# A change to a kernel

A Trainium2 kernel in raw Bass. Each change is traced through the code before it is run; then its result is given, and at the end why.

## The inputs

From the reference program:

~~~python
D_MODEL = 1024
BATCH = 1
SEQ = 512
DEPTH = 1
DEC_BATCH = 8
DEC_SEQ = 4
PAST_LEN = 2048
PAGE_SIZE = 128
ATT_HEADS = 8
ATT_KV_HEADS = 2
ATT_HEAD_DIM = 64
ATT_GROUP = ATT_HEADS // ATT_KV_HEADS
WINDOW = 128
ROPE_THETA = 10000.0
DN_HEADS = 4
DN_HEAD_DIM = 128
CONV_WIDTH = 4
DN_CHUNK = 64
MEM_LEN = 256
X_HEADS = 4
X_HEAD_DIM = D_MODEL // X_HEADS
N_KEYS = 128
N_EXPERTS = N_KEYS * N_KEYS
PEER_HEADS = 8
PEER_QDIM = 256
PEER_TOPK = 16
PEER_BLOCK = 128
LN_EPS = 1e-5
RMS_EPS = 1e-6
NEG_INF = -1e30
DEEPNORM_ALPHA = (2 * DEPTH) ** 0.25
DEEPNORM_BETA = (8 * DEPTH) ** -0.25
ATT_Q = ATT_HEADS * ATT_HEAD_DIM
ATT_KV = ATT_KV_HEADS * ATT_HEAD_DIM
DN_W = DN_HEADS * DN_HEAD_DIM
MIX_WIDTH = ATT_Q + DN_W
CONV_CH = 3 * DN_W
IN_SIZES = (ATT_Q, ATT_KV, ATT_KV, CONV_CH, DN_HEADS, DN_HEADS, DN_W)
IN_SPLITS = tuple(int(s) for s in np.cumsum(IN_SIZES)[:-1])
kernel_name = 'hymba_swa_gdn_peer_step'
~~~

The reference program's inputs, by name, type and shape:

~~~text
x_prompt: float32 [1, 512, 1024]
x_sample: float32 [8, 4, 1024]
cache_swa_k: float32 [1, 8, 128, 2, 64]
cache_swa_v: float32 [1, 8, 128, 2, 64]
state_dn: float32 [1, 8, 4, 128, 128]
state_dn_conv: float32 [1, 8, 3, 1536]
cache_mem_k: float32 [1, 8, 256, 4, 256]
cache_mem_v: float32 [1, 8, 256, 4, 256]
mem_prompt: float32 [1, 256, 1024]
w_in: float32 [1, 1024, 2824]
w_conv: float32 [1, 4, 1536]
dn_a_log: float32 [1, 4]
dn_dt_bias: float32 [1, 4]
dn_norm_g: float32 [1, 128]
attn_sinks: float32 [1, 8]
w_o: float32 [1, 1024, 1024]
ln1_g: float32 [1, 1024]
ln1_b: float32 [1, 1024]
w_cq: float32 [1, 1024, 1024]
w_ck: float32 [1, 1024, 1024]
w_cv: float32 [1, 1024, 1024]
w_co: float32 [1, 1024, 1024]
ln2_g: float32 [1, 1024]
ln2_b: float32 [1, 1024]
w_pq: float32 [1, 1024, 8, 256]
peer_keys1: float32 [1, 128, 128]
peer_keys2: float32 [1, 128, 128]
peer_u: float32 [1, 16384, 1024]
peer_v: float32 [1, 16384, 1024]
ln3_g: float32 [1, 1024]
ln3_b: float32 [1, 1024]
~~~

## The kernel

This version passes the check below. Parts that the changes do not touch are left out, as marked.

~~~python
from contextlib import ExitStack
import concourse.bass as bass
from concourse import mybir
F32 = mybir.dt.float32
F32R = mybir.dt.float32r
U32 = mybir.dt.uint32
ALU = mybir.AluOpType
ACT = mybir.ActivationFunctionType
AX = mybir.AxisListType.X
P = 128
D = 1024
KD = D // P
SEQ = 512
NB, NL = 8, 4
SAMP = NB * NL
TOK = SEQ + SAMP
HALF = TOK // 2
NT = 5
ROWS = [P, P, P, P, SAMP]
ALPHA = 2.0 ** 0.25
HD = 64
DNH, DK = 4, 128
MEM = 256
XH = 4
NK = 128
# ... lines 26 to 29 left out
CONV = 1536
CCH = CONV // P
# ... lines 32 to 38 left out
K_ID = _cols(P)
# ... lines 40 to 48 left out
K_IOTA = _cols(NK)
K_COS = _cols(NT * 32)
K_SIN = _cols(NT * 32)
K_HEAD = _cols(P)
K_SEL = _cols(SAMP)
K_N = _at
ARENA = 53200
A_CST = 0
A_X = A_CST + K_N
A_XT = A_X + NT * D
A_FREE = A_XT + KD * TOK
# ... lines 60 to 94 left out
class Steps:
    def __init__(self, sem):
        self.sem, self.n = sem, 0
# ... lines 98 to 100 left out
    def __call__(self, ins):
        self.n += 1
        ins.then_inc(self.sem, 1)
        self.eng.wait_ge(self.sem, self.n)
def words(c, at, *shape, rows=P):
    n = 1
    for s in shape:
        n *= s
    start = max(x for x in c.tensors if x <= at)
    v = c.tensors[start][0:rows, at - start:at - start + n]
    return shaped(v, *shape)
# ... lines 112 to 116 left out
def cst(c, at, n, rows=P):
# ... lines 118 to 120 left out
def bank(c, i, n=512, rows=P):
    return c.ps[0:rows, 512 * i:512 * i + n]
def tile_cols(n):
    return slice(P * n, P * n + ROWS[n])
A_HA = A_FREE
A_HD = A_HA + NT * 768
A_SIL = A_HD + NT * 520
# ... lines 128 to 134 left out
def projection_plan():
    plan = [("x", None, n, h) for n in range(NT) for h in range(2)] + [("state", None)]
# ... lines 137 to 143 left out
def phase_project(c):
# ... lines 145 to 147 left out
    ha = words(c, A_HA, NT, 768)
# ... lines 149 to 156 left out
    ident = cst(c, K_ID, P)
    plan = projection_plan()
    first, last = {}, {}
    for g, item in enumerate(plan):
        first.setdefault(item[1], g)
        last[item[1]] = g
    conv_group = {item[2]: g for g, item in enumerate(plan) if item[0] == "conv" and item[3] == 1}
    state_group = next(g for g, item in enumerate(plan) if item[0] == "state")
    consts_in, x_in, state_in = c.sem("consts_in"), [c.sem(f"x_in{n}") for n in range(NT)], c.sem("conv_state_in")
    piece_in = [c.sem(f"w_in_piece{s}") for s in range(4)]
    group_done, evacuated = c.sem("proj_group_done"), c.sem("proj_evacuated")
    pads, conv_done, sil_done = c.sem("conv_pads_set"), c.sem("conv_chunk_done"), c.sem("conv_silu_done")
    with nc.Block(no_gpsimd_drain=True) as block:
        @block.sync
        def _(sp):
            sp.dma_start(cst(c, 0, K_N), d.consts).then_inc(consts_in, 16)
            for n in range(NT):
                src = d.x_prompt[0, P * n:P * n + P] if n < 4 else d.x_sample.rearrange("b l d -> (b l) d")
                sp.dma_start(xa[0:ROWS[n], n], src).then_inc(x_in[n], 16)
            sp.dma_start(cs[0:24], d.state_dn_conv[0].rearrange("b j c -> (b j) c")).then_inc(state_in, 16)
            sp.dma_start(cs[24:28], d.w_conv[0]).then_inc(state_in, 16)
            for p, (c0, w) in enumerate(PIECES):
                if p >= 4:
                    sp.wait_ge(group_done, last[p - 4] + 1)
                src = d.w_in[0].rearrange("(k p) c -> p k c", p=P)[:, :, c0:c0 + w]
                sp.dma_start(ring[:, p % 4, :, 0:w], src).then_inc(piece_in[p % 4], 16)
        @block.tensor
        def _(pe):
            pe.wait_ge(consts_in, 16)
            for g, item in enumerate(plan):
                if g >= 8:
                    pe.wait_ge(evacuated, g - 7)
                kind, p = item[0], item[1]
# ... lines 190 to 193 left out
                if kind == "x":
# ... lines 195 to 198 left out
                    for j in range(4):
                        k = 4 * h + j
                        ins = pe.transpose(bank(c, g % 8)[:, r * j:r * j + r], xa[0:r, n, P * k:P * k + P], ident[0:r, 0:r])
                elif kind == "state":
                    pe.wait_ge(state_in, 32)
                    for j in range(CCH):
                        ins = pe.transpose(bank(c, g % 8)[:, 28 * j:28 * j + 28], cs[:, P * j:P * j + P], ident[0:28, 0:28])
                elif kind == "conv":
# ... lines 207 to 218 left out
        def _(act):
# ... lines 220 to 222 left out
            for g, item in enumerate(plan):
                act.wait_ge(group_done, g + 1)
                kind = item[0]
                src = bank(c, g % 8)
                if kind == "x":
                    n, h = item[2:]
                    r = ROWS[n]
                    ins = act.copy(xt[:, 4 * h:4 * h + 4, tile_cols(n)], src[:, 0:4 * r].rearrange("p (k t) -> p k t", k=4))
                elif kind == "state":
                    ins = act.copy(cw[:], src[:, 0:CCH * 28].rearrange("p (c j) -> p c j", j=28))
                elif kind == "conv":
                    ch, h = item[2:]
                    if h == 0:
                        ins = act.copy(hc[:, ch, 3:3 + HALF], src[:, 0:HALF])
                    else:
                        act.copy(hc[:, ch, 3 + HALF:3 + SEQ], src[:, 0:SEQ - HALF])
                        ins = act.copy(hcs[:, ch, :, 3:7], src[:, SEQ - HALF:HALF].rearrange("p (b l) -> p b l", l=NL))
                else:
                    n, c0, w, what = item[2:]
                    dst = {"b": hd[:, n, 0:8], "z": hd[:, n, 8:520], "q": ha[:, n, 0:512], "kv": ha[:, n, 512:768]}[what]
                    if what in "bz" and n == 4:
                        act.wait_ge(pads, 1)
                    ins = act.copy(dst[0:ROWS[n]], src[0:ROWS[n], 0:w])
                ins.then_inc(evacuated, 1)
                if kind == "conv" and item[3] == 1 and item[2] >= 1:
                    silu(item[2] - 1)
            silu(CCH - 1)
        @block.vector
        def _(v):
# ... lines 252 to 256 left out
            for j in range(CCH):
                ins = v.tensor_copy(hcs[:, j, :, 0:3], cw[:, j, 0:24].rearrange("p (b j) -> p b j", j=3))
            step(ins)
            for ch in range(CCH):
                v.wait_ge(evacuated, conv_group[ch] + 1)
                yp = sil[:, ch, 0:SEQ]
                ys = sil[:, ch, SEQ:TOK].rearrange("p (b l) -> p b l", l=NL)
                for j in range(4):
                    w = cw[:, ch, 24 + j:25 + j]
                    if j == 0:
                        v.tensor_scalar(yp, hc[:, ch, 0:SEQ], w, None, ALU.mult)
                        ins = v.tensor_scalar(ys, hcs[:, ch, :, 0:NL], w, None, ALU.mult)
                    else:
                        v.scalar_tensor_tensor(yp, hc[:, ch, j:j + SEQ], w, yp, ALU.mult, ALU.add)
                        ins = v.scalar_tensor_tensor(ys, hcs[:, ch, :, j:j + NL], w, ys, ALU.mult, ALU.add)
# ... lines 272 to 277 left out
A_CT = A_SIL + CCH * TOK + CCH * 27
# ... lines 279 to 282 left out
A_SM = A_QT + 5 * TOK
A_PT = A_SM + 2 * 1024
A_KC = A_PT + 1024
A_VC = A_KC + NB * P
A_KCT = A_VC + NB * P
A_QM = A_KCT + NB * P
# ... lines 289 to 295 stand in the diff
    sil = words(c, A_SIL, CCH, TOK)
    newc = words(c, A_NEWC, CCH, 27)
    ct = words(c, A_CT, NT, CONV)
    mix = words(c, A_MIX, NT, D)
    mixt = words(c, A_XT, KD, TOK)
    qr = words(c, A_QR, NT, 640)
    qt = words(c, A_QT, 5, TOK)
    sm = words(c, A_SM, 2, 4, 2 * P)
    pt = words(c, A_PT, 8, P)
    kc, vc, kct, qm = (words(c, a, NB, P) for a in (A_KC, A_VC, A_KCT, A_QM))
    nco = words(c, A_NCO, CONV, rows=27)
    rt = words(c, A_RT, 4, 10, 32)
    sink = words(c, A_SW1, 8)
    sink_rows = words(c, A_SW1 + 8, 2)
# ... lines 310 to 315 stand in the diff
    newc_out = c.sem("new_conv_rows_ready")
    scored, masked, expd, ptd, pt_out, av_done, av_out = (
        c.sem(x) for x in ("scores_done", "scores_masked", "exp_done", "probs_turned", "probs_turned_out", "window_av_done",
                           "window_av_out"))
    masked_s = c.sem("sample_scores_masked")
    stored = c.sem("window_stored")
    units = [(n, kv) for n in range(4) for kv in range(2)]
    turns = [("new", q) for q in range(3)] + [("conv", n, q) for n in range(NT) for q in range(3)]
    turns += [(w, n) for n in range(NT) for w in ("q", "k")] + [("cache", h) for h in range(2)]
    turn_no = {t: i for i, t in enumerate(turns)}
# ... lines 326 to 331 stand in the diff
                             allow_slow_non_contiguous=True).then_inc(sink_in, 16)
            sp.dma_start(kc[:], d.cache_swa_k[0].rearrange("b w h d -> w b (h d)")).then_inc(cache_in, 16)
            sp.dma_start(vc[:], d.cache_swa_v[0].rearrange("b w h d -> w b (h d)")).then_inc(cache_in, 16)
            sp.wait_ge(turned_out, 3)
            sp.dma_start(d.dn_conv_prompt[0, 0], nco[0:3]).then_inc(stored, 16)
            sp.dma_start(d.dn_conv_sample[0].rearrange("b j c -> (b j) c"), nco[3:27]).then_inc(stored, 16)
            sp.wait_ge(rotated, NT)
            flat = "b w h d -> b w (h d)"
            sp.dma_start(d.swa_k_prompt[0, 0].rearrange("w h d -> w (h d)"), qr[:, 3, 512:640]).then_inc(stored, 16)
            sp.dma_start(d.swa_v_prompt[0, 0].rearrange("w h d -> w (h d)"), ha[:, 3, 640:768]).then_inc(stored, 16)
            for b in range(NB):
                sp.dma_start(d.swa_k_sample[0].rearrange(flat)[b, P - NL:P], qr[NL * b:NL * b + NL, 4, 512:640]).then_inc(stored, 16)
                sp.dma_start(d.swa_v_sample[0].rearrange(flat)[b, P - NL:P], ha[NL * b:NL * b + NL, 4, 640:768]).then_inc(stored, 16)
# ... lines 345 to 353 stand in the diff
                o = bank(c, i % 4)
                if t[0] == "new":
                    for j in range(4):
                        ins = pe.transpose(o[0:27, P * j:P * j + P], newc[:, 4 * t[1] + j], ident)
                elif t[0] == "conv":
                    _, n, q = t
                    for j in range(4):
                        ins = pe.transpose(o[0:ROWS[n], P * j:P * j + P], sil[:, 4 * q + j, tile_cols(n)], ident)
                elif t[0] in "qk":
                    n, r = t[1], ROWS[t[1]]
                    pe.wait_ge(rotated, n + 1)
                    for j in range(4 if t[0] == "q" else 1):
                        c0 = P * j + (512 if t[0] == "k" else 0)
                        ins = pe.transpose(o[:, r * j:r * j + r], qr[0:r, n, c0:c0 + P], ident[0:r, 0:r])
                else:
                    pe.wait_ge(cache_in, 32)
# ... lines 370 to 375 stand in the diff
                    pe.wait_ge(masked, u - 1)
                hp = slice(HD * kv, HD * kv + HD)
                for j in range(4):
                    lo = 0 if n else P
# ... lines 380 to 383 left out
            def turn_probs(u):
# ... lines 385 to 389 left out
                for h in halves:
                    for j in range(4):
                        ins = pe.transpose(bank(c, 4 + h)[:, P * j:P * j + P], sm[:, u % 2, j, P * h:P * h + P], ident)
                ins.then_inc(ptd, 1)
            def values(u):
# ... lines 395 to 416 stand in the diff
                hp = slice(HD * kv, HD * kv + HD)
                o = bank(c, kv)
                for b in range(NB):
# ... lines 420 to 438 stand in the diff
                ins.then_inc(av_done, 1)
        @block.scalar
        def _(act):
            for i, t in enumerate(turns):
                act.wait_ge(turned, i + 1)
                o = bank(c, i % 4)
                if t[0] == "new":
                    ins = act.copy(nco[:, 512 * t[1]:512 * t[1] + 512], o[0:27])
                elif t[0] == "conv":
                    r = ROWS[t[1]]
                    ins = act.copy(ct[0:r, t[1], 512 * t[2]:512 * t[2] + 512], o[0:r])
                elif t[0] == "q":
                    r = ROWS[t[1]]
                    ins = act.copy(qt[:, 0:4, tile_cols(t[1])], o[:, 0:4 * r].rearrange("p (j t) -> p j t", j=4))
                elif t[0] == "k":
                    ins = act.copy(qt[:, 4, tile_cols(t[1])], o[:, 0:ROWS[t[1]]])
# ... lines 455 to 460 stand in the diff
                act.activation(dsk[:, u % 4], dsk[:, u % 4], ACT.Exp)
                for j in range(4):
                    ins = act.activation(sm[:, u % 2, j, lo:], sm[:, u % 2, j, lo:], ACT.Exp, bias=nmx[:, u % 4, j:j + 1],
                                         accum_out=ssum[:, u % 4, j:j + 1])
                ins.then_inc(expd, 1)
            def keep_probs(u):
                act.wait_ge(ptd, u + 1)
                for h in ((0, 1) if units[u][0] else (1,)):
                    ins = act.copy(pt[:, 4 * h:4 * h + 4], bank(c, 4 + h).rearrange("p (j q) -> p j q", j=4))
                ins.then_inc(pt_out, 1)
            for u in range(len(units) + 1):
                if u < len(units):
# ... lines 473 to 492 stand in the diff
            step = c.dve_step.on(v)
            for n in range(NT):
                r = ROWS[n]
                h = ha[0:r, n, 0:640].rearrange("p (h s d) -> p s h d", s=2, d=32)
# ... lines 497 to 512 left out
            def mask(u):
# ... lines 514 to 518 left out
                for i in range(2):
                    s = bank(c, 2 * (u % 2) + i).rearrange("p (j w) -> p j w", j=2)[:, :, lo:]
                    m = over(cst(c, K_SWA + lo, 2 * P - lo), 1, [P, 2, 2 * P - lo])
                    ins = v.scalar_tensor_tensor(sm[:, u % 2, 2 * i:2 * i + 2, lo:], s, HD ** -0.5, m, ALU.mult, ALU.add)
# ... lines 523 to 526 left out
                v.tensor_scalar(nmx[:, u % 4], mx[:, u % 4], -1.0, None, ALU.mult)
                v.tensor_tensor(dsk[:, u % 4], sk, mx[:, u % 4], ALU.subtract).then_inc(masked, 1)
            def divide(u):
                n, kv = units[u]
                v.wait_ge(expd, u + 1)
# ... lines 532 to 538 stand in the diff
            v.wait_ge(turned_out, len(turns))
            mask(0)
            mask(1)
            for u in range(nu):
                if u + 2 < nu:
                    mask(u + 2)
                divide(u)
            v.tensor_copy(qs.rearrange("p (j t) -> p j t", j=4), qt[:, 0:4, SEQ:TOK])
            v.tensor_tensor(qm[:].rearrange("p b (j t) -> p b j t", j=4), over(qt[:, 0:4, SEQ:TOK], 1, [P, NB, 4, SAMP]),
                            over(cst(c, K_BM, NB * SAMP).rearrange("p (b t) -> p b t", b=NB), 2, [P, NB, 4, SAMP]),
                            ALU.mult).then_inc(masked, 1)
            for kv in range(2):
                v.wait_ge(scored, nu + 1 + kv)
                v.wait_ge(ptd, nu)
                step(v.scalar_tensor_tensor(sm[:, kv, 0, 0:P + SAMP], bank(c, kv, P + SAMP), HD ** -0.5,
# ... lines 554 to 568 left out
A_S0 = A_SIL
# ... lines 570 to 573 left out
assert A_QE + 512 <= A_CT
# ... lines 575 to 579 left out
assert A_SM3 + 372 <= ARENA
def phase_delta(c):
# ... lines 582 to 590 left out
    def small(*shape):
# ... lines 592 to 595 left out
        assert at[0] <= ARENA
# ... lines 597 to 601 left out
    def unit(base, n, rows=P):
        r = ROWS[n]
        return words(c, base + 512 * n, 4, r, rows=rows)
    def mask(k_prompt, k_sample, n):
        return cst(c, k_prompt, P) if n < 4 else cst(c, k_sample, SAMP, SAMP)
    ident = cst(c, K_ID, P)
    s = c.sem
# ... lines 609 to 622 left out
    stored = s("delta_stored")
# ... lines 624 to 629 left out
    with nc.Block(no_gpsimd_drain=True) as block:
        @block.sync
        def _(sp):
# ... lines 633 to 637 left out
            sp.dma_start(d.dn_state_prompt[0, 0].rearrange("h k v -> k h v"), s_p).then_inc(stored, 16)
            sp.wait_ge(s_new, 8)
            sp.dma_start(d.dn_state_sample[0].rearrange("b h k v -> k (b h) v"), s_s[:].rearrange("p b h v -> p (b h) v")).then_inc(stored, 16)
            sp.wait_ge(stored, 32)
        @block.tensor
        def _(pe):
# ... lines 644 to 656 left out
            for n in range(NT):
# ... lines 658 to 663 left out
                for i, src in enumerate((ct[:, n, 0:512], ct[:, n, 512:1024], kb, qe)):
# ... lines 665 to 805 left out
        def _(v):
# ... lines 807 to 828 left out
            def rows(n, a, k, scale, out, heads=4):
                r = ROWS[n]
                src = ct[0:r, n, a:a + P * heads].rearrange("p (h k) -> p h k", h=heads)
# ... lines 832 to 837 left out
            for n in range(NT):
# ... lines 839 to 859 left out
                rows(n, 0, 0, eg, qe).then_inc(prepared, 1)
# ... lines 861 to 949 left out
        def _(pool):
            for n in range(NT):
                r = ROWS[n]
                for a in (A_T, A_TT):
                    ins = pool.tensor_copy(unit(a, n, r), over(ident[0:r, 0:r], 1, [r, 4, r]))
            ins.then_inc(units_set, 1)
            pool.wait_ge(beta_set, 1)
            def rows(n, a, scale, k, src=None):
                r = ROWS[n]
                o = ct[0:r, n, a:a + 512].rearrange("p (h k) -> p h k", h=4)
                return pool.tensor_tensor(o, o if src is None else src, over(scale[0:r, n, k:k + 4], 2, [r, 4, P]), ALU.mult)
            for n in range(NT):
                pool.wait_ge(prepared, n + 1)
                pool.wait_ge(turned3, n + 1)
                rows(n, 0, eg, 0, x1[0:ROWS[n], 0:512].rearrange("p (h k) -> p h k", h=4))
                rows(n, 512, eg, 4).then_inc(kg_set, 1)
            for n in range(NT):
                ins = rows(n, 1024, beta, 0)
# ... lines 968 to 979 left out
class LayerNorm:
    def __init__(self, c, name, gain_bias, at):
        self.c, self.xa, self.gb = c, words(c, A_X, NT, D), gain_bias
        self.stats, self.mean_var = words(c, at, NT, 12), words(c, at + NT * 12, NT, 2)
        self.gb_in, self.var_set, self.std_set, self.normed = (c.sem(name + x) for x in ("_gain_in", "_var_set", "_std_set", "_tile_done"))
# ... lines 985 to 988 left out
    def statistics(self, v, step, n):
        r = ROWS[n]
        st, mv = self.stats[0:r, n].rearrange("p (h s) -> p h s", h=2), self.mean_var[0:r, n]
# ... lines 992 to 994 left out
        step(v.bn_aggr(mv, self.stats[0:r, n]))
        v.tensor_scalar(mv[:, 1:2], mv[:, 1:2], LN_EPS, None, ALU.add).then_inc(self.var_set, 1)
    def root(self, act, n):
        r = ROWS[n]
        act.wait_ge(self.var_set, n + 1)
        mv = self.mean_var[0:r, n]
        act.activation(mv[:, 1:2], mv[:, 1:2], ACT.Sqrt).then_inc(self.std_set, 1)
    def finish(self, v, step, n):
        r = ROWS[n]
        x, mv = self.xa[0:r, n], self.mean_var[0:r, n]
        v.wait_ge(self.std_set, n + 1)
        step(v.reciprocal(mv[:, 1:2], mv[:, 1:2]))
        step(v.tensor_scalar(x, x, mv[:, 0:1], mv[:, 1:2], ALU.subtract, ALU.mult))
# ... lines 1008 to 1011 left out
def turn_x(pe, c, n, h, o):
    xa, ident, r = words(c, A_X, NT, D), cst(c, K_ID, P), ROWS[n]
    for j in range(4):
        k = 4 * h + j
        ins = pe.transpose(bank(c, o)[:, r * j:r * j + r], xa[0:r, n, P * k:P * k + P], ident[0:r, 0:r])
    return ins
def keep_turned_x(act, c, n, h, o):
    r = ROWS[n]
    return act.copy(words(c, A_XT, KD, TOK)[:, 4 * h:4 * h + 4, tile_cols(n)], bank(c, o, 4 * r).rearrange("p (k t) -> p k t", k=4))
L_G = A_FREE
R0 = L_G + 2 * D
R1, R2 = R0 + KD * D, R0 + 2 * KD * D
L_MEMT = R0 + 3 * KD * D
L_MEM = L_MEMT + KD * MEM
L_MKT = L_MEM + 2 * D
L_MV = L_MKT + KD * MEM
L_Q = L_MV + 2 * D
L_S = L_Q + KD * TOK
assert L_S + 1800 <= ARENA and R2 + KD * D > A_MIX
# ... lines 1031 to 1078 stand in the diff
                if g >= 8:
                    who = plan[g - 8][-1]
                    pe.wait_ge(by_act if who == "act" else by_dve, emptied(plan, g - 8, who))
                o = bank(c, g % 8)
                if kind == "mix":
                    r = ROWS[n]
# ... lines 1085 to 1110 stand in the diff
                else:
                    if h == 0:
                        pe.wait_ge(ln.normed, n + 1)
                    ins = turn_x(pe, c, n, h, g % 8)
                ins.then_inc(done, 1)
        @block.scalar
        def _(act):
            for g, (kind, n, h, who) in enumerate(plan):
                if who != "act":
                    if h:
                        ln.root(act, n)
                    continue
                act.wait_ge(done, g + 1)
                src = bank(c, g % 8)
                if kind == "mix":
# ... lines 1126 to 1136 stand in the diff
        @block.vector
        def _(v):
            step = c.dve_step.on(v)
            for i, (n, h) in enumerate(OUT_ORDER):
                g, r = plan.index(("out", n, h, "dve")), ROWS[n]
                v.wait_ge(done, g + 1)
# ... lines 1143 to 1150 left out
X_PT = R0
X_P = X_PT + XH * 2 * TOK
X_K, X_V = R1, R1 + 2 * 2 * D
X_KT = L_MEMT
X_QM = L_G
assert MEM * XH == D and X_P + 2 * D <= R1 and X_KT + 2 * KD * MEM <= L_MKT
def phase_cross(c):
    nc, d = c.nc, c.dram
    xa, xt, ot = words(c, A_X, NT, D), words(c, A_XT, KD, TOK), words(c, A_XT, KD, TOK)
    w_cq, w_co = words(c, R1, KD, D), words(c, R2, KD, D)
    mkt, mv, q = words(c, L_MKT, KD, MEM), words(c, L_MV, 2, D), words(c, L_Q, KD, TOK)
    pt, pr = words(c, X_PT, XH, 2, TOK), words(c, X_P, 2, XH, MEM)
    ks, kt = words(c, X_K, 2, 2 * D), words(c, X_KT, 2, KD * MEM)
    vs = [words(c, at, 2 * D) for at in (X_V, X_V + 2 * D, L_MKT, L_MV, X_K, X_K + 2 * D, X_V, X_V + 2 * D)]
    qm = words(c, X_QM, NB, KD, SAMP)
    pm, om = words(c, X_KT, NB, XH * 2, SAMP), words(c, X_KT + 2 * D, D, rows=SAMP)
    ident = cst(c, K_ID, P)
    mx, sums = words(c, L_S + LayerNorm.SIZE, NT, 4), words(c, L_S + LayerNorm.SIZE + 20, NT, 4)
    ln = LayerNorm(c, "ln2", words(c, L_G, 2 * D), L_S)
    scale = (D // XH) ** -0.5
    s = c.sem
# ... lines 1172 to 1174 left out
    av, av_out = s("cross_av_done"), s("cross_av_out")
    pm_set, om_set, om_turned = s("sample_probs_masked"), s("sample_av_rows_set"), s("sample_av_turned")
    k_in, v_in = [s(f"mem_k_in{i}") for i in range(2)], [s(f"mem_v_in{b}") for b in range(NB)]
    k_turned, k_out_act, k_out_dve, k_used, v_used = (s("mem_k_" + x) for x in ("turned", "out_act", "out_dve", "scored", "v_used"))
    od, resid, x2d, x2_out = s("cross_out_done"), s("cross_residual_set"), s("x2_turned"), s("x2_turned_out")
    with nc.Block(no_gpsimd_drain=True) as block:
# ... lines 1181 to 1201 left out
        def _(pe):
            pe.wait_ge(c.wcq_in, 16)
            for g in range(16):
# ... lines 1205 to 1207 left out
                for k in range(KD):
                    ins = pe.matmul(bank(c, g % 8, HALF), w_cq[:, k, P * ch:P * ch + P], xt[:, k, HALF * h:HALF * h + HALF], start=(k == 0), stop=(k == KD - 1))
                ins.then_inc(q_done, 1)
            pe.wait_ge(q_out, 16)
            def scores(n):
                if n >= 2:
                    pe.wait_ge(expd, n - 1)
                for h in range(XH):
                    for e in range(2):
                        ins = pe.matmul(bank(c, 2 * (n % 2) + h // 2)[:, MEM * (h % 2):MEM * (h % 2) + MEM], q[:, 2 * h + e, tile_cols(n)],
                                        mkt[:, 2 * h + e], start=(e == 0), stop=(e == 1))
                ins.then_inc(scored, 1)
            def turn_probs(n):
# ... lines 1221 to 1224 left out
                for m in range(2):
                    for h in range(XH):
                        ins = pe.transpose(bank(c, 4 + m)[:, r * h:r * h + r], pr[0:r, n % 2, h, P * m:P * m + P], ident[0:r, 0:r])
# ... lines 1228 to 1234 left out
            for g in range(KD):
                if g >= 2:
                    pe.wait_ge(av_out, g - 1)
                for m in range(2):
                    ins = pe.matmul(bank(c, 6 + g % 2), mv[:, m, P * g:P * g + P], pt[:, g // 2, m, 0:SEQ], start=(m == 0), stop=(m == 1))
                ins.then_inc(av, 1)
            pe.wait_ge(expd, 4)
            pe.wait_ge(av_out, KD)
            pe.wait_ge(qm_set, 1)
            for b in range(NB):
# ... lines 1245 to 1248 left out
                for m in range(2):
                    for ch in range(KD):
                        ins = pe.transpose(bank(c, 2 * m + ch // 4)[:, P * (ch % 4):P * (ch % 4) + P], ks[:, b % 2, D * m + P * ch:D * m + P * ch + P], ident)
# ... lines 1252 to 1254 left out
                for h in range(XH):
                    for e in range(2):
                        ch = 2 * h + e
                        ins = pe.matmul(bank(c, 6 + h // 2, 512, SAMP)[:, MEM * (h % 2):MEM * (h % 2) + MEM], qm[:, b, ch], kt[:, b % 2, MEM * ch:MEM * ch + MEM],
# ... lines 1259 to 1275 left out
            pe.wait_ge(av_out, KD + 1)
            pe.wait_ge(c.wco_in, 16)
# ... lines 1278 to 1295 left out
        def _(act):
# ... lines 1297 to 1319 left out
            for g in range(KD):
                act.wait_ge(av, g + 1)
                act.copy(ot[:, g, 0:SEQ], bank(c, 6 + g % 2)).then_inc(av_out, 1)
            for b in range(NB):
# ... lines 1324 to 1326 left out
                dst = kt[:, b % 2].rearrange("p (c m t) -> p c m t", c=KD, m=2)
# ... lines 1328 to 1337 left out
            act.copy(ot[:, :, SEQ:TOK], bank(c, 2, KD * SAMP).rearrange("p (c t) -> p c t", c=KD)).then_inc(av_out, 1)
# ... lines 1339 to 1345 left out
        def _(v):
# ... lines 1347 to 1355 left out
            def divide(n):
# ... lines 1357 to 1360 left out
                v.tensor_tensor(x, x, over(sums[0:r, n], 2, [r, XH, MEM]), ALU.mult).then_inc(prob_set, 1)
            v.wait_ge(q_out, 16)
            bm = cst(c, K_BM, NB * SAMP).rearrange("p (b t) -> p b t", b=NB)
            v.tensor_tensor(qm[:], over(q[:, :, SEQ:TOK], 1, [P, NB, KD, SAMP]), over(bm, 2, [P, NB, KD, SAMP]), ALU.mult).then_inc(qm_set, 1)
# ... lines 1365 to 1369 left out
            for b in range(NB):
# ... lines 1371 to 1373 left out
                dst = kt[:, b % 2].rearrange("p (c m t) -> p c m t", c=KD, m=2)
# ... lines 1375 to 1382 left out
            v.tensor_tensor(pm[:], over(ps, 1, [P, NB, 2 * XH, SAMP]), over(bm, 2, [P, NB, 2 * XH, SAMP]), ALU.mult).then_inc(pm_set, 1)
# ... lines 1384 to 1398 left out
def passes3(pe, out, weights, moving, start=True, stop=True):
    last = len(weights) - 1
# ... lines 1401 to 1403 left out
        ins = pe.matmul(out, w[LO], m[HI], start=False, stop=stop and k == last)
# ... lines 1405 to 1413 left out
def phase_scores(c):
# ... lines 1415 to 1419 left out
    ident = cst(c, K_ID, P)
    s = c.sem
# ... lines 1422 to 1521 left out
DN = SEQ - GATHERED
# ... lines 1523 to 1552 left out
def after(eng, sem, n):
    if not isinstance(n, int) or n > 0:
        eng.wait_ge(sem, n)
# ... lines 1556 to 1572 left out
def phase_hidden(c):
# ... lines 1574 to 1587 left out
    ident, iota, one_head = cst(c, K_ID, P), cst(c, K_IOTA, NK), cst(c, K_HEAD, P)
# ... lines 1589 to 1593 left out
    s = c.sem
    u_in, hid_stored, gates_stored = ([s(f"{x}{i}") for i in range(2)] for x in ("expert_u_in", "hidden_stored", "gates_stored"))
    turned, ut_kept, ut_low, hid_done, gelu_done = (s("expert_" + x) for x in ("u_turned", "u_kept", "u_low_set", "hidden_done", "gelu_done"))
    picked, pairs_turned, pairs_out, exps, sums, gates_set = (s("peer_" + x) for x in (
        "tile_picked", "pairs_turned", "pairs_turned_out", "gate_exps", "gate_sums", "gates_set"))
    hot_set, hot_first, made, gkept = s("one_hots_set"), s("first_one_hots_set"), s("gates_made"), s("gates_kept")
# ... lines 1600 to 1609 left out
    with nc.Block(no_gpsimd_drain=True) as block:
# ... lines 1611 to 1644 left out
        def _(pe):
            def turn(n, slot, b):
                for h in range(2):
# ... lines 1648 to 1651 left out
                    ins.then_inc(turned, 1)
# ... lines 1653 to 1671 left out
            def tokens(tg, slot, j):
                if isinstance(tg, int) and tg == 0 and j == 0:
                    pe.wait_ge(gates_set, 1)
                for i in range(4 * j, 4 * j + 4):
# ... lines 1676 to 1681 left out
                    ins.then_inc(made, 1)
# ... lines 1683 to 1696 left out
        def _(act):
            def keep(n, b):
                after(act, hid_done, n - 1)
                for h in range(2):
                    act.wait_ge(turned, 2 * n + 1 + h)
# ... lines 1702 to 1713 left out
            def tokens(tg, slot, j):
                if j == 0:
                    after(act, gates_stored[slot], loads(tg, slot) - 16)
                for i in range(4 * j, 4 * j + 4):
                    act.wait_ge(made, tg * QG + (i + 1))
# ... lines 1719 to 1901 left out
O_G = O_V + 2 * 2 * D
# ... lines 1903 to 1906 left out
O_A = A_XT
FFN_S = O_A
O_AG = O_A + D
O_RX = O_AG + D
assert O_RX + D <= PICKS
def phase_combine(c):
# ... lines 1913 to 1916 left out
    acc, acc_g, ffn_s, turned_out = words(c, O_A, D), words(c, O_AG, D), words(c, FFN_S, D, rows=SAMP), words(c, O_G, KD, DN)
    ids, gate_q = words(c, PICKS, ROWSETS).bitcast(U32), words(c, PICKS + 2 * ROWSETS, ROWSETS)
    ident = cst(c, K_ID, P)
    s = c.sem
# ... lines 1921 to 1927 left out
    with nc.Block(no_gpsimd_drain=True) as block:
# ... lines 1929 to 1973 left out
        def _(act):
            def body(g, slot):
                for b in range(GB):
# ... lines 1977 to 1982 left out
                    act.copy(gr[:, slot, HI, TOK * b:TOK * b + DN], gated[:, b % 2]).then_inc(g_hi, 1)
            looped(act, STATIC, NG - TAIL, NG, body)
            act.wait_ge(out_done, NK)
            for k in range(0, KD, 2):
                act.copy(turned_out[:, k], bank(c, k, DN)).then_inc(out_act, 1)
# ... lines 1988 to 1999 left out
        def _(v):
# ... lines 2001 to 2031 left out
            for k in range(1, KD, 2):
                v.tensor_copy(turned_out[:, k], bank(c, k, DN)).then_inc(out_dve, 1)
            v.wait_ge(out_dve, KD // 2)
def phase_finish(c):
# ... lines 2036 to 2038 left out
    resid, stored = c.sem("ffn_residual_set"), c.sem("y_stored")
    with nc.Block(no_gpsimd_drain=True) as block:
        @block.sync
        def _(sp):
            ln.load(sp, d.ln3_g, d.ln3_b)
            for n in range(NT):
                sp.wait_ge(ln.normed, n + 1)
                dst = d.y_prompt[0, P * n:P * n + P] if n < 4 else d.y_sample.rearrange("b l d -> (b l) d")
                sp.dma_start(dst, xa[0:ROWS[n], n]).then_inc(stored, 16)
            sp.wait_ge(stored, 16 * NT)
# ... lines 2049 to 2075 left out
def run_phases(c, phases):
    nc = c.nc
    for phase in phases:
        own = []
        c.sem = lambda name: own.append(nc.alloc_semaphore(name)) or own[-1]
# ... lines 2081 to 2087 left out
        c.ps = ctx.enter_context(nc.psum_tensor("ps", [P, 8 * 512], F32))
# ... lines 2089 to 2139 left out
~~~

## The check

Each version is built for the chip and then run in the instruction-level simulator with its race detector on. The run must end, and the outputs must be finite and agree with the reference within bounds. A version can fail by a data race, a semaphore race, a deadlock, NaN or inf, wrong values, a read of memory that it has not written, or a refusal by the build. The simulator fills memory that was never written with NaN and refuses most reads of bytes that still belong to an earlier tile. The race detector takes semaphore waits and drains, with what follows from them, as order. Queue order serves between TensorE's matmuls and transposes, except in the row-tile case below; on another engine it does not order a compute instruction's write after an earlier compute instruction's read, whatever the distance. It also counts as data races, when nothing orders them, two engines on one PSUM bank and 32-partition quadrant, reads included; two matmuls from different row tiles of one tiling mode into one bank and quadrant; and two Pool instructions in which different Q7 cores both read or both write the same 16 partitions, the cores being counted from each operand's start partition. A wait on an engine's compute instruction covers its earlier compute instructions. Most reads of SBUF or PSUM bytes last written under another tensor's name are refused, padding included.

## Change 1, to the kernel above

~~~diff
--- before.py
+++ after.py
@@ -289,7 +289,11 @@
 A_NCO = A_QM + NB * P
 A_RT = A_SM
 A_SW1 = A_NCO + CONV
-assert A_SW1 + 300 <= ARENA
+A_MEMT = A_XT + 4 * TOK
+M_RING = 3
+XD = D // XH
+assert A_SW1 + 300 <= ARENA and A_MEMT + KD * MEM <= A_FREE and M_RING * KD * XD <= CCH * TOK
+MEM_AFTER = {1: 0, 3: 1, 5: 2}
 def phase_window(c):
     nc, d = c.nc, c.dram
     ha = words(c, A_HA, NT, 768)
@@ -310,6 +314,11 @@
     mx, nmx, dsk, ssum, den = (words(c, A_SW1 + 16 + 16 * i, 4, 4) for i in range(5))
     qs = words(c, A_SW1 + 96, 4 * SAMP)
     ident = cst(c, K_ID, P)
+    memt, w_mem = words(c, A_MEMT, KD, MEM), words(c, A_SIL, M_RING, KD, XD)
+    mem, made = [mixt[:, k, 0:512] for k in range(4)], [mixt[:, k, 0:512].rearrange("p (m c) -> p m c", m=2) for k in range(4)]
+    mem_in, mem_w_in = c.sem("mem_in"), [c.sem(f"mem_weight_in{i}") for i in range(M_RING)]
+    mem_turned, mem_turned_out, mem_done, mem_out = (c.sem("mem_" + x) for x in ("turned", "turned_out", "projected", "projected_out"))
+    mem_stored = [c.sem(f"mem_stored{i}") for i in range(4)]
     sink_in, cache_in = c.sem("sinks_in"), c.sem("window_cache_in")
     turned, turned_out = c.sem("turned"), c.sem("turned_out")
     rotated = c.sem("tile_rotated")
@@ -326,6 +335,8 @@
     with nc.Block(no_gpsimd_drain=True) as block:
         @block.sync
         def _(sp):
+            for i in range(4):
+                sp.dma_start(mem[i], d.mem_prompt[0, P * (i // 2):P * (i // 2) + P, 512 * (i % 2):512 * (i % 2) + 512]).then_inc(mem_in, 16)
             sp.dma_start(sink, d.attn_sinks[0].partition_broadcast(P)).then_inc(sink_in, 16)
             for j in range(4):
                 sp.dma_start(sink_rows[SAMP * j:SAMP * j + SAMP], d.attn_sinks[0, j:8:4].partition_broadcast(SAMP),
@@ -345,9 +356,34 @@
             sp.wait_ge(cache_in, 32)
             sp.dma_start(d.swa_k_sample[0, :, 0:P - NL].rearrange("b w h d -> w b (h d)"), kc[NL:P]).then_inc(stored, 16)
             sp.dma_start(d.swa_v_sample[0, :, 0:P - NL].rearrange("b w h d -> w b (h d)"), vc[NL:P]).then_inc(stored, 16)
+            def load_weight(i):
+                w = (d.w_ck, d.w_cv)[i // XH][0].rearrange("(k p) c -> p k c", p=P)
+                sp.dma_start(w_mem[:, i % M_RING], w[:, :, XD * (i % XH):XD * (i % XH) + XD]).then_inc(mem_w_in[i % M_RING], 16)
+            sp.wait_ge(turned_out, len(turns))
+            for i in range(M_RING):
+                load_weight(i)
+            for i in range(2 * XH):
+                sp.wait_ge(mem_out, i + 1)
+                dst = (d.mem_k_prompt, d.mem_v_prompt)[i // XH][0, 0].rearrange("(m p) h c -> p m h c", p=P)
+                sp.dma_start(dst[:, :, i % XH], made[i % 4]).then_inc(mem_stored[i % 4], 16)
+                if i + M_RING < 2 * XH:
+                    load_weight(i + M_RING)
             sp.wait_ge(stored, 16 * (4 + 2 * NB + 2))
+            for i in range(4):
+                sp.wait_ge(mem_stored[i], 32)
         @block.tensor
         def _(pe):
+            def project_memory(i):
+                pe.wait_ge(mem_w_in[i % M_RING], 16 * (i // M_RING + 1))
+                if i:
+                    pe.wait_ge(mem_out, i)
+                else:
+                    pe.wait_ge(mem_turned_out, 4)
+                for m in range(2):
+                    for k in range(KD):
+                        ins = pe.matmul(bank(c, 7)[:, XD * m:XD * m + XD], memt[:, k, P * m:P * m + P], w_mem[:, i % M_RING, k],
+                                        start=(k == 0), stop=(k == KD - 1))
+                ins.then_inc(mem_done, 1)
             for i, t in enumerate(turns):
                 if i >= 4:
                     pe.wait_ge(turned_out, i - 3)
@@ -370,6 +406,13 @@
                     for j in range(4):
                         ins = pe.transpose(o[:, P * j:P * j + P], kc[:, 4 * t[1] + j], ident)
                 ins.then_inc(turned, 1)
+            pe.wait_ge(mem_in, 64)
+            for i in range(4):
+                if i >= 2:
+                    pe.wait_ge(mem_turned_out, i - 1)
+                for j in range(4):
+                    ins = pe.transpose(bank(c, 6 + i % 2)[:, P * j:P * j + P], mem[i][:, P * j:P * j + P], ident)
+                ins.then_inc(mem_turned, 1)
             def scores(u):
                 n, kv = units[u]
                 if u >= 2:
@@ -395,22 +438,27 @@
                 n, kv = units[u]
                 halves = (0, 1) if n else (1,)
                 pe.wait_ge(pt_out, u + 1)
-                if u >= 2:
-                    pe.wait_ge(av_out, u - 1)
+                if u:
+                    pe.wait_ge(av_out, u)
                 for j in range(4):
                     for h in halves:
                         v = ha[:, n - 1 + h, 640 + HD * kv:704 + HD * kv]
-                        ins = pe.matmul(bank(c, 6 + u % 2)[:, HD * j:HD * j + HD], pt[:, 4 * h + j], v,
+                        ins = pe.matmul(bank(c, 6)[:, HD * j:HD * j + HD], pt[:, 4 * h + j], v,
                                         start=(h == halves[0]), stop=(h == 1))
                 ins.then_inc(av_done, 1)
             pe.wait_ge(turned_out, len(turns))
             scores(0)
             scores(1)
+            pe.wait_ge(mem_turned_out, 4)
             for u in range(len(units)):
                 turn_probs(u)
                 if u + 2 < len(units):
                     scores(u + 2)
                 values(u)
+                if u in MEM_AFTER:
+                    project_memory(MEM_AFTER[u])
+            project_memory(3)
+            project_memory(4)
             nu = len(units)
             pe.wait_ge(masked, nu + 1)
             for kv in range(2):
@@ -420,19 +468,23 @@
                     pe.matmul(o[:, 0:P], qm[hp, b], kct[hp, b], start=(b == 0), stop=(b == NB - 1))
                 ins = pe.matmul(o[:, P:P + SAMP], qs[hp], qt[hp, 4, SEQ:TOK], start=True, stop=True)
                 ins.then_inc(scored, 1)
+            project_memory(5)
+            project_memory(6)
             pe.wait_ge(pt_out, nu)
             pe.wait_ge(av_out, nu)
             for kv in range(2):
                 pe.wait_ge(masked, nu + 2 + kv)
                 pe.transpose(bank(c, 4 + kv)[:, 0:P], sm[:, kv, 0, 0:P], ident)
                 pe.transpose(bank(c, 4 + kv)[0:SAMP, P:2 * P], sm[:, kv, 0, P:P + SAMP], ident).then_inc(ptd, 1)
+            project_memory(7)
             for kv in range(2):
                 pe.wait_ge(pt_out, nu + 1 + kv)
                 pk = pt[:, 2 * kv].rearrange("p (j q b l) -> p q b j l", q=2, b=NB, l=NL)
                 pn = pt[0:SAMP, 2 * kv + 1].rearrange("p (j q t) -> p q j t", q=2, t=SAMP)
                 for q in range(2):
-                    o = bank(c, 6 + kv)[HD * q:HD * q + HD, 0:2 * SAMP].rearrange("p (j b l) -> p b j l", b=NB, l=NL)
-                    pe.matmul(bank(c, 6 + kv)[HD * q:HD * q + HD, 0:2 * SAMP], ha[0:SAMP, 4, 640 + HD * kv:704 + HD * kv],
+                    new = bank(c, (6, 0)[kv])[HD * q:HD * q + HD, 0:2 * SAMP]
+                    o = new.rearrange("p (j b l) -> p b j l", b=NB, l=NL)
+                    pe.matmul(new, ha[0:SAMP, 4, 640 + HD * kv:704 + HD * kv],
                               pn[:, q], start=True, stop=False)
                     for b in range(NB):
                         ins = pe.matmul(o[:, b], vc[:, b, HD * kv:HD * kv + HD], pk[:, q, b], start=False, stop=(b == NB - 1))
@@ -455,6 +507,15 @@
                 else:
                     ins = act.copy(kct[:, 4 * t[1]:4 * t[1] + 4], o.rearrange("p (b w) -> p b w", b=4))
                 ins.then_inc(turned_out, 1)
+            for i in range(4):
+                act.wait_ge(mem_turned, i + 1)
+                act.copy(memt[:, 4 * (i % 2):4 * (i % 2) + 4, P * (i // 2):P * (i // 2) + P],
+                         bank(c, 6 + i % 2).rearrange("p (k t) -> p k t", k=4)).then_inc(mem_turned_out, 1)
+            def keep_memory(i):
+                act.wait_ge(mem_done, i + 1)
+                if i >= 4:
+                    act.wait_ge(mem_stored[i % 4], 16)
+                act.copy(made[i % 4], bank(c, 7).rearrange("p (m c) -> p m c", m=2)).then_inc(mem_out, 1)
             def exps(u):
                 lo = 0 if units[u][0] else P
                 act.wait_ge(masked, u + 1)
@@ -473,20 +534,28 @@
                     exps(u)
                 if u:
                     keep_probs(u - 1)
+                if u - 2 in MEM_AFTER:
+                    keep_memory(MEM_AFTER[u - 2])
             nu = len(units)
+            keep_memory(3)
+            keep_memory(4)
             for kv in range(2):
                 act.wait_ge(masked_s, kv + 1)
                 act.activation(dsk[:, kv, 0:1], dsk[:, kv, 0:1], ACT.Exp)
                 act.activation(sm[:, kv, 0, 0:P + SAMP], sm[:, kv, 0, 0:P + SAMP], ACT.Exp, bias=nmx[:, kv, 0:1],
                                accum_out=ssum[:, kv, 0:1]).then_inc(expd, 1)
+            keep_memory(5)
+            keep_memory(6)
             for kv in range(2):
                 act.wait_ge(ptd, nu + 1 + kv)
                 act.copy(pt[:, 2 * kv], bank(c, 4 + kv)[:, 0:P])
                 act.copy(pt[0:SAMP, 2 * kv + 1], bank(c, 4 + kv)[0:SAMP, P:2 * P]).then_inc(pt_out, 1)
             for kv in range(2):
                 act.wait_ge(av_done, nu + 1 + kv)
+                if kv == 0:
+                    keep_memory(7)
                 act.copy(mixt[:, 2 * kv:2 * kv + 2, SEQ:TOK],
-                         bank(c, 6 + kv)[:, 0:2 * SAMP].rearrange("p (j t) -> p j t", j=2)).then_inc(av_out, 1)
+                         bank(c, (6, 0)[kv])[:, 0:2 * SAMP].rearrange("p (j t) -> p j t", j=2)).then_inc(av_out, 1)
             act.wait_ge(av_out, nu + 2)
         @block.vector
         def _(v):
@@ -532,7 +601,7 @@
                 step(v.tensor_tensor(den[:, u % 4], ssum[:, u % 4], dsk[:, u % 4], ALU.add))
                 step(v.reciprocal(den[:, u % 4], den[:, u % 4]))
                 v.wait_ge(av_done, u + 1)
-                o = bank(c, 6 + u % 2)[:, 0:4 * HD].rearrange("p (j d) -> p j d", j=4)
+                o = bank(c, 6)[:, 0:4 * HD].rearrange("p (j d) -> p j d", j=4)
                 v.tensor_tensor(mix[:, n, 256 * kv:256 * kv + 256].rearrange("p (j d) -> p j d", j=4), o,
                                 over(den[:, u % 4], 2, [P, 4, HD]), ALU.mult).then_inc(av_out, 1)
             nu = len(units)
@@ -1031,48 +1100,37 @@
 OUT_ORDER = [(0, 0), (1, 0), (0, 1), (1, 1)] + [(n, h) for n in range(2, NT) for h in range(2)]
 def mix_plan():
     plan = [("mix", n, h, "act") for n in range(NT) for h in range(2) if n < 4 or h]
-    plan += [("mem", m, h, "act") for m in range(2) for h in range(2)]
     plan += [("out", n, h, "dve") for n, h in OUT_ORDER]
-    plan += [("mk", m, h, "act") for m in range(2) for h in range(2)]
     plan += [("mkt", m, h, "act") for m in range(2) for h in range(2)]
-    plan += [("mv", m, h, "act") for m in range(2) for h in range(2)]
     return plan + [("x1", n, h, "act") for n in range(NT) for h in range(2)]
 def emptied(plan, g, engine):
     return sum(1 for item in plan[:g + 1] if item[-1] == engine)
 def phase_mix(c):
     nc, d = c.nc, c.dram
     xa, xt, mix = words(c, A_X, NT, D), words(c, A_XT, KD, TOK), words(c, A_MIX, NT, D)
-    w_o, w_ck, w_cv = (words(c, a, KD, D) for a in (R0, R1, R2))
-    memt, mem = words(c, L_MEMT, KD, MEM), words(c, L_MEM, 2, D)
+    w_o, w_cq, w_co = (words(c, a, KD, D) for a in (R0, R1, R2))
     mkt, mv, mk = words(c, L_MKT, KD, MEM), words(c, L_MV, 2, D), words(c, L_Q, 2, D)
     ident = cst(c, K_ID, P)
     plan = mix_plan()
     last = {item[0]: g for g, item in enumerate(plan)}
     ln = LayerNorm(c, "ln1", words(c, L_G, 2 * D), L_S)
     wo_in = [c.sem(f"w_o_in{h}") for h in range(2)]
-    mem_in, wck_in, wcv_in = (c.sem(x) for x in ("mem_in", "w_ck_in", "w_cv_in"))
+    mk_in, mv_in = c.sem("mem_k_back"), c.sem("mem_v_back")
     done, by_act, by_dve = c.sem("mix_group_done"), c.sem("mix_emptied_act"), c.sem("mix_emptied_dve")
-    stored = c.sem("mem_kv_stored")
     c.wcq_in, c.wco_in = c.shared_sem("w_cq_in"), c.shared_sem("w_co_in")
     rows = "(k p) c -> p k c"
     with nc.Block(no_gpsimd_drain=True) as block:
         @block.sync
         def _(sp):
-            sp.dma_start(mem, d.mem_prompt[0].rearrange("(m p) c -> p m c", p=P)).then_inc(mem_in, 16)
             for h in range(2):
                 sp.dma_start(w_o[:, :, 512 * h:512 * h + 512], d.w_o[0].rearrange(rows, p=P)[:, :, 512 * h:512 * h + 512]).then_inc(wo_in[h], 16)
             ln.load(sp, d.ln1_g, d.ln1_b)
-            sp.dma_start(w_ck, d.w_ck[0].rearrange(rows, p=P)).then_inc(wck_in, 16)
+            sp.dma_start(mk, d.mem_k_prompt[0, 0].rearrange("(m p) h c -> p m (h c)", p=P)).then_inc(mk_in, 16)
+            sp.dma_start(w_cq, d.w_cq[0].rearrange(rows, p=P)).then_inc(c.wcq_in, 16)
+            sp.dma_start(mv, d.mem_v_prompt[0, 0].rearrange("(m p) h c -> p m (h c)", p=P)).then_inc(mv_in, 16)
             sp.wait_ge(by_act, emptied(plan, last["mix"], "act"))
-            sp.dma_start(w_cv, d.w_cv[0].rearrange(rows, p=P)).then_inc(wcv_in, 16)
-            sp.wait_ge(done, last["mk"] + 1)
-            sp.dma_start(w_ck, d.w_cq[0].rearrange(rows, p=P)).then_inc(c.wcq_in, 16)
-            sp.wait_ge(by_act, emptied(plan, last["mk"], "act"))
-            sp.dma_start(d.mem_k_prompt[0, 0].rearrange("(m p) h c -> p m (h c)", p=P), mk).then_inc(stored, 16)
-            sp.wait_ge(by_act, emptied(plan, last["mv"], "act"))
-            sp.dma_start(d.mem_v_prompt[0, 0].rearrange("(m p) h c -> p m (h c)", p=P), mv).then_inc(stored, 16)
-            sp.dma_start(w_cv, d.w_co[0].rearrange(rows, p=P)).then_inc(c.wco_in, 16)
-            sp.wait_ge(stored, 32)
+            sp.dma_start(w_co, d.w_co[0].rearrange(rows, p=P)).then_inc(c.wco_in, 16)
+            sp.wait_ge(mv_in, 16)
         @block.tensor
         def _(pe):
             for g, (kind, n, h, _) in enumerate(plan):
@@ -1085,26 +1143,14 @@
                     for j in range(4):
                         k = 4 * h + j
                         ins = pe.transpose(o[:, r * j:r * j + r], mix[0:r, n, P * k:P * k + P], ident[0:r, 0:r])
-                elif kind == "mem":
-                    pe.wait_ge(mem_in, 16)
-                    for j in range(4):
-                        k = 4 * h + j
-                        ins = pe.transpose(o[:, P * j:P * j + P], mem[:, n, P * k:P * k + P], ident)
                 elif kind == "out":
                     if n == 0:
                         pe.wait_ge(wo_in[h], 16)
                         pe.wait_ge(by_act, emptied(plan, last["mix"], "act"))
                     for k in range(KD):
                         ins = pe.matmul(o[0:ROWS[n]], xt[:, k, tile_cols(n)], w_o[:, k, 512 * h:512 * h + 512], start=(k == 0), stop=(k == KD - 1))
-                elif kind in ("mk", "mv"):
-                    if (n, h) == (0, 0):
-                        pe.wait_ge(wck_in if kind == "mk" else wcv_in, 16)
-                        pe.wait_ge(by_act, emptied(plan, last["mem"], "act"))
-                    w = w_ck if kind == "mk" else w_cv
-                    for k in range(KD):
-                        ins = pe.matmul(o, memt[:, k, P * n:P * n + P], w[:, k, 512 * h:512 * h + 512], start=(k == 0), stop=(k == KD - 1))
                 elif kind == "mkt":
-                    pe.wait_ge(by_act, emptied(plan, last["mk"], "act"))
+                    pe.wait_ge(mk_in, 16)
                     for j in range(4):
                         k = 4 * h + j
                         ins = pe.transpose(o[:, P * j:P * j + P], mk[:, n, P * k:P * k + P], ident)
@@ -1126,11 +1172,8 @@
                     r = ROWS[n]
                     cols = tile_cols(n)
                     ins = act.copy(xt[:, 4 * h:4 * h + 4, cols], src[:, 0:4 * r].rearrange("p (k t) -> p k t", k=4))
-                elif kind in ("mem", "mkt"):
-                    dst = memt if kind == "mem" else mkt
-                    ins = act.copy(dst[:, 4 * h:4 * h + 4, P * n:P * n + P], src.rearrange("p (k t) -> p k t", k=4))
-                elif kind in ("mk", "mv"):
-                    ins = act.copy((mk if kind == "mk" else mv)[:, n, 512 * h:512 * h + 512], src)
+                elif kind == "mkt":
+                    ins = act.copy(mkt[:, 4 * h:4 * h + 4, P * n:P * n + P], src.rearrange("p (k t) -> p k t", k=4))
                 else:
                     ins = keep_turned_x(act, c, n, h, g % 8)
                 ins.then_inc(by_act, 1)
~~~

### Trace

**1. The hunks.**
- Layout: adds `A_MEMT`, `M_RING`, `XD`, `MEM_AFTER` and the asserts.
- Window setup: `memt` in the A_XT words, `w_mem` over sil, `mem`/`made` over `mixt[:, 0:4, 0:512]`, and twelve semaphores.
- Window sync: memory loads, eight weight slices, eight stores and the final waits.
- Window tensor: `project_memory` in bank 7, memory transposes in banks 6 and 7, `values` in bank 6 only, and sample values in banks 6 and 0.
- Window scalar: memt copies, `keep_memory`, and sample output from banks 6 and 0.
- Window vector: `divide` reads bank 6.
- Mix: groups mem, mk and mv go. mk and mv return from DRAM by DMA. w_cq and w_co go straight to R1 and R2.

**2. Do the new views fit?** `A_MEMT` is A_XT + 2176, and 2176 + 2048 = 4224, inside KD*TOK = 4352. `w_mem` takes 3*8*256 = 6144 of 6528 words. `mixt` and `sil` are each one slice, so both views stay inside the tensors that `words` picks. `made` uses columns 0..511 of k 0..3. The sample result goes to `mixt[:, 2 * kv:2 * kv + 2, SEQ:TOK]`, columns 512..543. They are disjoint.

**3. Memory input.** Four DMAs give mem_in 64, and the tensor queue waits for the whole 64. Piece i holds rows 128*(i//2) and columns 512*(i%2). Its transposes go to bank 6+i%2, and the copy goes to `memt[:, 4 * (i % 2)..., P * (i // 2)...]`, the right half and rows. At i=2 the wait is mem_turned_out 1, which frees bank 6; i=3 waits 2, which frees bank 7. Turns use only banks 0..3. `pe.wait_ge(mem_turned_out, 4)` stands before values(0) in bank 6 and again in `project_memory(0)`.

**4. Could the weights overwrite sil too early?** `sp.wait_ge(turned_out, len(turns))` stands before the first load, and each turned_out follows its transpose. newc lies after sil's 6528 words, so nothing live is overwritten.

**5. Ring arithmetic.** Slots for i=0..7 are 0,1,2,0,1,2,0,1. The waits `16 * (i // M_RING + 1)` are 16,16,16,32,32,32,48,48. Load 3 follows mem_out 1, load 4 follows mem_out 2, load 7 follows mem_out 5. mem_out i+1 implies mem_done i+1, so the matmuls on that slot have finished reading. It also implies that the earlier count on that slot's semaphore was waited for, so two loads never share a pending count.

**6. Staging and stores.** `keep_memory(0)` overwrites mem[0]; the scalar queue has already waited for all four mem_turned, so the transposes have read it. `keep_memory(4)` waits mem_stored[0] at 16, the first store. The second store is issued after mem_out 5, later than that wait, so only one increment set can meet it. i=7 uses mem_stored[3] likewise. The ends are all 32, as waited. The destination `[:, :, i % XH]` is p, m, c = 128,2,256, the same as `made`.

**7. Projection in bank 7.** Two groups of 256 columns run one after the other. The second start clears the bank's bits, but the first group is complete. The Trainium skill's PSUM page says the clear touches bits and not data, so columns 0..255 survive. Each later project waits mem_out i, so the scalar read of bank 7 is over. Contraction order over k matches the removed mk and mv groups.

**8. values on one bank.** For u=1 the wait is av_out 1, for u=7 it is 7. Vector order is mask(u+2), then divide(u). For values(u), divide(u-1) stands behind mask(u+1), which needs scores(u+1), issued one trip earlier. No cycle. Bank 6 is written only after its previous reader.

**9. Interleaving with the scalar queue.** After values(1) comes project 0. The scalar queue reaches keep 0 at u=3, after exps(3) and keep_probs(2). turn_probs(2) follows project 0 with no wait on mem_out, and scores(3) was issued in trip 1. values(3) needs keep_probs(3) at u=4, behind keep 0, whose project is already issued. Project 1 needs mem_out 1, available by then. Trip 5 is alike: keep 1 at u=5 comes before keep_probs(5) at u=6. Project 2 is kept at u=7, before keep_probs(7). Projects 3 and 4 then meet keeps 3 and 4.

**10. Sample tail, deadlock?** Sample scores stand before project 5. Project 5 needs mem_out 5, from keep 4, before the sample exps. Project 6 needs keep 5, after the sample exps. Those need masked_s, fed by scores already issued, and ptd nu, already issued. keep 6 stands before the ptd waits, and project 6 stands before the transposes. Project 7 needs mem_out 7. The scalar side takes av_done nu+1 and then keep 7, whose matmuls are earlier in the tensor queue. Every chain points backwards. Vector lines 554 to 568 are left out; the visible masked, masked_s and expd targets are unchanged.

**11. Bank 0 for sample kv=1.** Sample scores kv=0 used it and the vector engine read it. The tensor queue waits masked nu+2 and nu+3 before the transposes, and the value matmuls come after both. The last scalar copy reads `(6, 0)[kv]`, matching. Bank 6 is free by `pe.wait_ge(av_out, nu)`. Bank 7's scalar read in keep 7 can run beside writes to bank 0, a separate bank.

**12. Do the early mk and mv loads hit mix?** From A_FREE, R1 = 10240, R2 = 18432, L_MEMT = 26624, L_MV = 32768, L_Q = 34816. A_MIX's defining line is left out, but `R2 + KD * D > A_MIX` puts its start below 26624, so its 5120 words end below 31744. mv and mk lie above that. w_cq goes where w_ck was loaded, equally early. w_co at R2 still follows `by_act, emptied(plan, last["mix"], "act")`.

**13. DRAM round trip.** Issue order on a queue would not order the read-back. The window waits 32 on every mem_stored before its block ends, so the data has landed. mkt waits mk_in 16, and the sync queue waits mv_in 16 before cross reads mv. Head-slice layout (h c) equals the read-back layout. The removed stores took the `stored, 32` wait with them.

**14. The shorter mix plan.** 9 mix, 10 out, 4 mkt and 10 x1 make 33 groups. At g=17 the wait is for g=9, by the vector engine; at g=19 for g=11. Out groups depend on the scalar engine only through mix, which is complete. Root n waits var_set, which comes from out groups, and x1 follows normed. x1's copies into xt wait done on groups behind every out matmul. No key into `last` other than "mix" remains.

**15. Weighing.** No fault is found. The riskiest access is `keep_memory(i)` for i>=4 overwriting a staging block still being stored; `act.wait_ge(mem_stored[i % 4], 16)` closes it. Remaining doubt lies in left-out lines: tensor boundaries and types, the hidden sample vector code and block ends. The forecast is a pass.

Verdict before the run: it passes the check (chance of passing: 83 in 100).

### Result

The version passed the check. It also gave the right result on a Trainium2 chip.

## Why change 1 passed

A near version failed with a data race:

~~~text
PsumBankConflict: PSUM bank conflict (core 0): PE WRITE(ps) and the earlier DVE READ(ps) both use PSUM bank 6, partitions 0-31, and nothing orders them: the earlier instruction is DVE instruction #205 and engine PE is only synchronized with DVE instructions through #202.
Prior Instruction I-1805 : DVE TensorTensor wait:S[window_av_done]>=1 out=[dt.float32@layer_set+20972:[[41096, 128], [1, 256]]] in=[dt.float32@ps_set+3072:[[4096, 128], [1, 256]], dt.float32@layer_set+40796:[[41096, 128], [1, 4], [0, 64]]] op=AluOpType.mult  update:S[window_av_out]++1
[cut]
~~~

From that version to this one:

~~~diff
--- before.py
+++ after.py
@@ -439,10 +439,10 @@
                 halves = (0, 1) if n else (1,)
                 pe.wait_ge(pt_out, u + 1)
-                if u >= 2:
-                    pe.wait_ge(av_out, u - 1)
+                if u:
+                    pe.wait_ge(av_out, u)
                 for j in range(4):
                     for h in halves:
                         v = ha[:, n - 1 + h, 640 + HD * kv:704 + HD * kv]
-                        ins = pe.matmul(bank(c, 6)[:, 256 * (u % 2) + HD * j:256 * (u % 2) + HD * j + HD], pt[:, 4 * h + j], v,
+                        ins = pe.matmul(bank(c, 6)[:, HD * j:HD * j + HD], pt[:, 4 * h + j], v,
                                         start=(h == halves[0]), stop=(h == 1))
                 ins.then_inc(av_done, 1)
@@ -483,5 +483,5 @@
                 pn = pt[0:SAMP, 2 * kv + 1].rearrange("p (j q t) -> p q j t", q=2, t=SAMP)
                 for q in range(2):
-                    new = bank(c, 6)[HD * q:HD * q + HD, 2 * SAMP * kv:2 * SAMP * kv + 2 * SAMP]
+                    new = bank(c, (6, 0)[kv])[HD * q:HD * q + HD, 0:2 * SAMP]
                     o = new.rearrange("p (j b l) -> p b j l", b=NB, l=NL)
                     pe.matmul(new, ha[0:SAMP, 4, 640 + HD * kv:704 + HD * kv],
@@ -556,5 +556,5 @@
                     keep_memory(7)
                 act.copy(mixt[:, 2 * kv:2 * kv + 2, SEQ:TOK],
-                         bank(c, 6)[:, 2 * SAMP * kv:2 * SAMP * kv + 2 * SAMP].rearrange("p (j t) -> p j t", j=2)).then_inc(av_out, 1)
+                         bank(c, (6, 0)[kv])[:, 0:2 * SAMP].rearrange("p (j t) -> p j t", j=2)).then_inc(av_out, 1)
             act.wait_ge(av_out, nu + 2)
         @block.vector
@@ -602,5 +602,5 @@
                 step(v.reciprocal(den[:, u % 4], den[:, u % 4]))
                 v.wait_ge(av_done, u + 1)
-                o = bank(c, 6)[:, 256 * (u % 2):256 * (u % 2) + 256].rearrange("p (j d) -> p j d", j=4)
+                o = bank(c, 6)[:, 0:4 * HD].rearrange("p (j d) -> p j d", j=4)
                 v.tensor_tensor(mix[:, n, 256 * kv:256 * kv + 256].rearrange("p (j d) -> p j d", j=4), o,
                                 over(den[:, u % 4], 2, [P, 4, HD]), ALU.mult).then_inc(av_out, 1)
~~~

The easiest break is bank 6. `values(u)` writes it for every unit and `divide(u)` reads it on another engine. `if u: pe.wait_ge(av_out, u)` makes each write follow the divide before it: `values(1)` waits for 1, `values(7)` for 7.

The near version used alternate 256-column halves of bank 6 and waited only from u = 2, for `u - 1`. Its message names DVE #205, waiting `window_av_done>=1` and reading `ps` at word 3072 = 6 * 512, which is `divide(0)`. The PE write is not identified; likely it is `values(1)`, which had no `av_out` wait. Disjoint columns did not help. The message and the PSUM page both count bank and 32-partition quadrant, and the page measured the error on trn2 for a TensorE write beside a VectorE read at disjoint columns.

The sample tail had the same shape: kv = 1 wrote other columns of bank 6 with no wait for the scalar copy of kv = 0. `bank(c, (6, 0)[kv])` separates them. Bank 0 is reached after `pe.wait_ge(masked, nu + 2 + kv)`. That the near tail would be reported is not run.

No cycle arises: `divide(u-1)` sits behind `mask(u+1)`, whose scores were issued a trip before `values(u)`. The projections keep bank 7, guarded by `mem_out`. The chip run agreed.

The trace in hindsight. The forecast was right. Step 8 decided it, by setting the `av_out` wait of each `values(u)` against its previous reader and ruling out a cycle; step 11 did the same for banks 6 and 0 in the tail. Recounts hold: 4224 of 4352 words, 6144 of 6528, 33 mix groups, weight waits 16 to 48, and L_Q 34816 from A_FREE. Steps 4, 9, 10, 11 and 12 leaned on left-out lines: where newc starts, the waits in `turn_probs`, the sample vector code, and the start of mix. The result settles those doubts for this program: no deadlock, no race and no stale read was reported, and the chip gave the right values.

To carry over. When a change gives up a PSUM bank and packs two alternating buffers into the halves of another, check that every TensorE write waits for the latest reader of the whole bank and quadrant, not just for the reader of its own columns.
